# Rebalancing the front phase: per-chunk splitting of the small projection weights, the RMS sums of the second token tile, rope scratch in PSUM, and PE warm-up counts

A Trainium2 kernel in Tile, reviewed for correctness before it was run.

## The reference

~~~python
import math
import jax, jax.numpy as jnp
from jax import lax
import numpy as np
D_MODEL = 1024
BATCH = 1
SEQ = 512
DEPTH = 1
N_META = 16
BLOCK_Q = 128
RMS_EPS = 1e-6
MLA_HEADS = 16
MLA_Q_RANK = 256
MLA_KV_RANK = 128
MLA_NOPE_DIM = 64
MLA_ROPE_DIM = 32
MLA_V_DIM = 64
MLA_WIDTH = MLA_HEADS * MLA_V_DIM
MLA_SCALE = 1.0 / math.sqrt(MLA_NOPE_DIM + MLA_ROPE_DIM)
ROPE_THETA = 10000.0
FOX_HEADS = 16
FOX_HEAD_DIM = 64
FOX_WIDTH = FOX_HEADS * FOX_HEAD_DIM
FOX_SCALE = 1.0 / math.sqrt(FOX_HEAD_DIM)
IN_SPLITS = (MLA_Q_RANK, MLA_KV_RANK, MLA_ROPE_DIM, MLA_WIDTH,
             FOX_WIDTH, FOX_WIDTH, FOX_WIDTH, FOX_HEADS, FOX_WIDTH,
             D_MODEL, D_MODEL)
IN_WIDTH = sum(IN_SPLITS)
kernel_name = 'hybrid_mla_fox_gated_merge'
def rmsnorm(x, g):
    xf = x.astype(jnp.float32)
    y = xf * lax.rsqrt(jnp.mean(xf * xf, axis=-1, keepdims=True) + RMS_EPS)
    return (y * g.astype(jnp.float32)).astype(x.dtype)
def rope(x, pos):
    half = x.shape[-1] // 2
    inv_freq = ROPE_THETA ** (-jnp.arange(half, dtype=jnp.float32) / half)
    ang = pos.astype(jnp.float32)[:, None] * inv_freq[None, :]
    cos, sin = jnp.cos(ang), jnp.sin(ang)
    x1 = x[..., :half].astype(jnp.float32)
    x2 = x[..., half:].astype(jnp.float32)
    return jnp.concatenate([x1 * cos - x2 * sin, x1 * sin + x2 * cos], axis=-1).astype(x.dtype)
def causal_block_attention(q, k, v, scale, cum=None):
    B, H, L, _ = q.shape
    n_real = L - N_META
    nb = n_real // BLOCK_Q
    key_pos = jnp.arange(L)
    def attend(qb, qpos, cq=None):
        s = jnp.einsum('bhqd,bhkd->bhqk', qb, k, preferred_element_type=jnp.float32) * scale
        if cq is not None:
            s = s + (cq[..., :, None] - cum[:, :, None, :])
        s = jnp.where(key_pos[None, :] <= qpos[:, None], s, -jnp.inf)
        p = jax.nn.softmax(s, axis=-1)
        return jnp.einsum('bhqk,bhkd->bhqd', p.astype(v.dtype), v)
    out_meta = attend(q[:, :, :N_META], key_pos[:N_META],
                      None if cum is None else cum[:, :, :N_META])
    def to_blocks(a):
        a = a[:, :, N_META:]
        a = a.reshape((B, H, nb, BLOCK_Q) + a.shape[3:])
        return jnp.moveaxis(a, 2, 0)
    xs = (to_blocks(q), key_pos[N_META:].reshape(nb, BLOCK_Q))
    if cum is not None:
        xs = xs + (to_blocks(cum),)
    out_real = lax.map(lambda args: attend(*args), xs)
    out_real = jnp.moveaxis(out_real, 0, 2).reshape(B, H, n_real, v.shape[-1])
    return jnp.concatenate([out_meta, out_real], axis=2)
def setup_inputs(seed: int = 0) -> dict:
    key = jax.random.key(seed)
    ks = jax.random.split(key, 13)
    f32 = jnp.float32
    def gain(k, n):
        return 1.0 + 0.1 * jax.random.normal(k, (DEPTH, n), f32)
    def dense(k, fan_in, fan_out):
        return jax.random.normal(k, (DEPTH, fan_in, fan_out), f32) * fan_in ** -0.5
    return {
        'x': jax.random.normal(ks[0], (BATCH, SEQ, D_MODEL), f32),
        'meta_tokens': jax.random.normal(ks[1], (N_META, D_MODEL), f32),
        'pre_norm_g': gain(ks[2], D_MODEL),
        'w_in': dense(ks[3], D_MODEL, IN_WIDTH),
        'fox_forget_b': jax.random.uniform(ks[4], (DEPTH, FOX_HEADS), f32, 1.0, 4.0),
        'mla_q_norm_g': gain(ks[5], MLA_Q_RANK),
        'mla_kv_norm_g': gain(ks[6], MLA_KV_RANK),
        'w_uq': dense(ks[7], MLA_Q_RANK, MLA_HEADS * (MLA_NOPE_DIM + MLA_ROPE_DIM)),
        'w_ukv': dense(ks[8], MLA_KV_RANK, MLA_HEADS * (MLA_NOPE_DIM + MLA_V_DIM)),
        'w_br_mla': dense(ks[9], MLA_WIDTH, D_MODEL),
        'w_br_fox': dense(ks[10], FOX_WIDTH, D_MODEL),
        'w_out': dense(ks[11], D_MODEL, D_MODEL),
        'post_norm_g': gain(ks[12], D_MODEL),
    }
def reference(x, meta_tokens, pre_norm_g, w_in, fox_forget_b, mla_q_norm_g, mla_kv_norm_g,
              w_uq, w_ukv, w_br_mla, w_br_fox, w_out, post_norm_g):
    B, S, D = x.shape
    L = S + N_META
    pos = jnp.arange(L)
    h = jnp.concatenate([jnp.broadcast_to(meta_tokens[None].astype(x.dtype), (B, N_META, D)), x], axis=1)
    split_idx = np.cumsum(IN_SPLITS)[:-1].tolist()
    def fox_heads(t):
        return t.reshape(B, L, FOX_HEADS, FOX_HEAD_DIM).transpose(0, 2, 1, 3)
    for l in range(DEPTH):
        u = rmsnorm(h, pre_norm_g[l])
        proj = u @ w_in[l]
        (cq, ckv, k_pe_raw, z_mla, fq, fk, fv, f_logit, z_fox, gate_a, gate_b) = jnp.split(proj, split_idx, axis=-1)
        q = (rmsnorm(cq, mla_q_norm_g[l]) @ w_uq[l]).reshape(B, L, MLA_HEADS, MLA_NOPE_DIM + MLA_ROPE_DIM).transpose(0, 2, 1, 3)
        kv = (rmsnorm(ckv, mla_kv_norm_g[l]) @ w_ukv[l]).reshape(B, L, MLA_HEADS, MLA_NOPE_DIM + MLA_V_DIM).transpose(0, 2, 1, 3)
        q_nope, q_pe = q[..., :MLA_NOPE_DIM], q[..., MLA_NOPE_DIM:]
        k_nope, v_mla = kv[..., :MLA_NOPE_DIM], kv[..., MLA_NOPE_DIM:]
        k_pe = rope(k_pe_raw, pos)[:, None]
        q_m = jnp.concatenate([q_nope, rope(q_pe, pos)], axis=-1)
        k_m = jnp.concatenate([k_nope, jnp.broadcast_to(k_pe, (B, MLA_HEADS, L, MLA_ROPE_DIM))], axis=-1)
        o_mla = causal_block_attention(q_m, k_m, v_mla, MLA_SCALE)
        o_mla = o_mla.transpose(0, 2, 1, 3).reshape(B, L, MLA_WIDTH)
        y_mla = (o_mla * jax.nn.silu(z_mla)) @ w_br_mla[l]
        log_f = jax.nn.log_sigmoid((f_logit + fox_forget_b[l]).astype(jnp.float32)).transpose(0, 2, 1)
        cum = jnp.cumsum(log_f, axis=-1)
        o_fox = causal_block_attention(fox_heads(fq), fox_heads(fk), fox_heads(fv), FOX_SCALE, cum)
        o_fox = o_fox.transpose(0, 2, 1, 3).reshape(B, L, FOX_WIDTH)
        y_fox = (o_fox * jax.nn.silu(z_fox)) @ w_br_fox[l]
        mixed = (jax.nn.sigmoid(gate_a) * y_mla + jax.nn.sigmoid(gate_b) * y_fox) @ w_out[l]
        h = h + rmsnorm(mixed, post_norm_g[l])
    return h[:, N_META:]
_drawn_inputs = setup_inputs
def setup_inputs(seed=0):
    import zlib
    import numpy as np
    out = dict(_drawn_inputs(seed))
    spreads = {}
    factors = {}
    for name, (base, spread) in spreads.items():
        noise = np.random.default_rng([zlib.crc32(name.encode()), seed]).standard_normal(out[name].shape)
        drawn = base * np.exp(spread * noise) if base else spread * noise
        out[name] = __import__('jax').numpy.asarray(drawn.astype(out[name].dtype))
    for name, factor in factors.items():
        out[name] = (out[name] * factor).astype(out[name].dtype)
    return out
~~~

## The kernel before

This version passed the check below.

Parts that the change does not touch are left out, as marked.

~~~python
import math
from contextlib import ExitStack, nullcontext
import numpy as np
import concourse.bass as bass
import concourse.tile as tile
from concourse import mybir
from concourse.masks import make_identity
from concourse._compat import with_exitstack
F32 = mybir.dt.float32
F32R = mybir.dt.float32r
F16 = mybir.dt.float16
BF16 = mybir.dt.bfloat16
I32 = mybir.dt.int32
AF = mybir.ActivationFunctionType
ALU = mybir.AluOpType
AX = mybir.AxisListType
PSUM = bass.MemoryType.PSUM
DRAM = bass.MemoryType.DRAM
D = 1024
S = 512
META = 16
L = S + META
NH = 16
KD = D // 128
EPS = 1e-6
R_Q = 256
R_KV = 128
NOPE = 64
ROPE = 32
HD = 64
THETA = 10000.0
O_CQ, O_ZM, O_FQ, O_FK, O_FV, O_F, O_ZF, O_GA, O_GB = 0, 416, 1440, 2464, 3488, 4512, 4528, 5552, 6576
NSM = R_Q + R_KV + ROPE + NH
SC_MLA = 1.0 / math.sqrt(NOPE + ROPE)
SC_FOX = 1.0 / math.sqrt(HD)
NEG = -1.0e30
PSCALE = 512.0
GRP = ((0, 1, 2), (3,))
SF_STEP = 272
PN_STEP = 5
HALF = 272
ROW = 64
# ... lines 43 to 45 left out
def block_kernel(ctx: ExitStack, tc: tile.TileContext, x, meta_tokens, pre_norm_g, w_in, fox_forget_b,
# ... lines 47 to 56 left out
    const = ctx.enter_context(tc.tile_pool(name="const", bufs=1))
    dram = ctx.enter_context(tc.tile_pool(name="dram", bufs=1, space=DRAM))
    ident = const.tile([128, 128], F32, tag="ident", name="ident")
    make_identity(nc, ident)
    eps_t = const.tile([128, 32], F32, tag="eps", name="eps_t")
    nc.gpsimd.memset(eps_t[:, 0:1], EPS)
    nc.gpsimd.memset(eps_t[:, 1:2], 4.0 * EPS)
    uT0 = [const.tile([128, KD, ROW + L - META], F32R, tag=n, name=n) for n in ("uTh", "uTl")]
    uTh, uTl = (t[:, :, ROW - META :] for t in uT0)
    padp = ctx.enter_context(tc.tile_pool(name="padp", bufs=1, side="right"))
    pad = padp.tile([128, 56], F32, tag="pad", name="pad")
    c_dram = dram.tile([NH, L], F32, tag="cdram", name="c_dram")
    qpe_dram = dram.tile([NH, 2, 2, 16, S], F32, tag="qpedram", name="qpe_dram")
    wp = ctx.enter_context(tc.tile_pool(name="wp", bufs=3))
    uid = [0]
    written, sums_out = [False], []
    behind, lead, exps, halved, lowered = [], [], [], {}, {}
    def dma(out, src, start=None):
        with tc.issue_after(sums_out[0]) if written[0] and sums_out else nullcontext():
            ins = (start or nc.sync.dma_start)(out=out, in_=src)
        if written[0]:
            tc.keep_in_program_order(ins)
        return ins.ins
    def mm(*a, **k):
        nc.tensor.matmul(*a, **k)
    def tps(*a):
# ... lines 83 to 85 left out
    def wload(srcs):
        uid[0] += 1
        u = uid[0]
        raw = wp.tile([128, 1024], F32, tag="wraw", name=f"wraw{u}")
# ... lines 90 to 100 left out
        return u, raw, parts, n
    low = [nc.gpsimd]
    def wsplit(ld):
        u, raw, parts, n = ld
        wh, wl = (wp.tile([128, 1024], F32R, tag=t, name=f"{t}{u}") for t in ("wh", "wl"))
        with tc.issue_after(behind[0]) if behind else nullcontext():
            nc.scalar.copy(wh[:, :n], raw[:, :n])
        split_lo(low[0], wl[:, :n], raw[:, :n], wh[:, :n])
        return [(wh[:, o : o + w], wl[:, o : o + w]) for o, w in parts]
# ... lines 110 to 121 left out
    def by_k(part, nk):
        h, l = (t.rearrange("p (k f) -> p k f", k=nk) for t in part)
        return (lambda k: h[:, k, :]), (lambda k: l[:, k, :])
    def passes(ps, wh, wl, ah, al, nk, sl):
        n = 0
        for k in range(nk):
            for w, a in ((wh, ah), (wh, al), (wl, ah)):
                mm(ps, w(k), a(k)[:, sl], start=(n == 0), stop=(n == 3 * nk - 1))
                n += 1
    thp = ctx.enter_context(tc.tile_pool(name="thp", bufs=5, side="right"))
    cctx = ExitStack()
    cqk = cctx.enter_context(tc.tile_pool(name="cqk", bufs=1))
    cTh = cqk.tile([128, 3, L], F32R, tag="cTh", name="cTh")
    cTl = cqk.tile([128, 3, L], F32R, tag="cTl", name="cTl")
    accp = ctx.enter_context(tc.tile_pool(name="accp", bufs=3, space=PSUM))
    def acc(name):
        return accp.tile([128, 512], F32, tag="acc", name=name)
    ths = {}
    def unit(name, getw, act, nk, sls, done):
        st = {}
        out = []
        def prep():
            if "w" not in st:
                st["w"] = getw()
            return True
        for i, sl in enumerate(sls):
            n = sl.stop - sl.start
            for k in range(nk):
                def fn(i=i, sl=sl, k=k, n=n):
                    if "b" not in st:
                        st["b"] = prep()
                        for load in getattr(out[0][1], "nxt", ()):
                            load()
                    if k == 0:
                        st["ps"] = acc(f"{name}{i}")
                    ps = st["ps"][:, :n]
                    (wh, wl), (ah, al) = st["w"], act(k)
                    for q, (w, a) in enumerate(((wh, ah), (wh, al), (wl, ah))):
                        mm(ps, w(k), a[:, sl], start=(k == 0 and q == 0), stop=(k == nk - 1 and q == 2))
                    if k == nk - 1:
                        done(i, ps)
# ... lines 163 to 167 left out
    REAL = [slice(META, L)]
    ALLT = [slice(0, HALF), slice(HALF, L)]
# ... lines 170 to 175 left out
    def win_w(off, i):
        return weights(lambda: [win[:, :, off + 128 * i : off + 128 * i + 128]], lambda w: by_k(w[0], KD))
    def run(steps):
        for _, fn in steps:
            fn()
    fctx = ExitStack()
    hlp = fctx.enter_context(tc.tile_pool(name="hlp", bufs=2))
    fx = fctx.enter_context(tc.tile_pool(name="fx", bufs=1))
    CT = fx.tile([128, L], F32R, tag="CT", name="CT")
    ONE = fx.tile([128, 128], F32R, tag="ONE", name="ONE")
    KP = [fx.tile([128, L], F32R, tag=n, name=n) for n in ("KPH", "KPL")]
    nc.vector.memset(f32(CT), 0.0)
    nc.vector.memset(f32(ONE), 0.0)
    for h in range(2):
        nc.vector.memset(f32(ONE[64 * h : 64 * h + 2, :]), 1.0)
    nc.gpsimd.memset(f32(KP[1]), 0.0)
    hls = {}
    def hl_done(key, n, w):
        def done(i, ps):
            if i == 0:
                hls[key] = hlp.tile([128, 2, n], F32R, tag=f"hl{key[0]}", name="hl" + "".join(map(str, key)))
# ... lines 197 to 199 left out
            with tc.high_priority(offset=30):
                halved[key, i] = nc.scalar.copy(hl[:, 0, o : o + w_], ps).ins
                lowered[key, i] = split_lo(nc.vector, hl[:, 1, o : o + w_], ps, hl[:, 0, o : o + w_]).ins
        return done
# ... lines 204 to 208 left out
    with ExitStack() as ph:
        pa = ph.enter_context(tc.tile_pool(name="pa", bufs=2))
        pa1 = ph.enter_context(tc.tile_pool(name="pa1", bufs=1))
        pal = lctx.enter_context(tc.tile_pool(name="pal", bufs=1, side="right"))
        ppt = ph.enter_context(tc.tile_pool(name="ppt", bufs=2, space=PSUM))
        pps = ph.enter_context(tc.tile_pool(name="pps", bufs=2, space=PSUM, side="right"))
        warm = pa1.tile([1, 16], F32, tag="warm", name="warm")
# ... lines 216 to 218 left out
        def load_h(t):
            pool, tag = (wp, "wraw") if t < 3 else (pa, "ht")
            hts[t] = pool.tile([128, D], F32, tag=tag, name=f"ht{t}")
            if t == 0:
                for sl in halves:
                    nc.sync.dma_start(hts[t][:, sl], x2[0:128, sl])
            elif t < 4:
                nc.sync.dma_start(hts[t], x2[128 * t : 128 * t + 128])
# ... lines 227 to 229 left out
        g8 = pa1.tile([KD, 128], F32, tag="g8", name="g8")
        nc.sync.dma_start(g8, pre_norm_g[0].rearrange("(k p) -> k p", p=128))
        gcol = pa1.tile([128, KD], F32, tag="gcol", name="gcol")
        load_h(1)
        wsh = pa1.tile([128, KD, NSM], F32R, tag="wsh", name="wsh")
        wsl = pa1.tile([128, KD, NSM], F32R, tag="wsl", name="wsl")
        wsr = []
        nsm0 = NSM - NH
        for c in range(4):
            r = pa.tile([128, 2, NSM], F32, tag="wsr", name=f"wsr{c}", bufs=4)
            nc.sync.dma_start(r[:, :, 0:nsm0], win[:, 2 * c : 2 * c + 2, 0:nsm0])
            nc.sync.dma_start(r[:, :, nsm0:], win[:, 2 * c : 2 * c + 2, O_F : O_F + NH])
            wsr.append(r)
        def small_hi(c, copy):
            return copy(wsh[:, 2 * c : 2 * c + 2, :], wsr[c])
        def small_lo(c, eng):
            cs = slice(2 * c, 2 * c + 2)
            return eng.tensor_tensor(out=wsl[:, cs, :], in0=wsr[c], in1=f32(wsh[:, cs, :]), op=ALU.subtract)
        for t in (2, 4, 3):
            load_h(t)
        gq = pa1.tile([128, R_Q + R_KV], F32, tag="gq", name="gq")
        nc.sync.dma_start(gq[:, 0:R_Q], mla_q_norm_g[0:1].broadcast_to([128, R_Q]))
        nc.sync.dma_start(gq[:, R_Q:], mla_kv_norm_g[0:1].broadcast_to([128, R_KV]))
        rt = pa1.tile([128, 5, 4, 16], F32, tag="rt", name="rt")
        nc.sync.dma_start(rt, rope_tok)
        fb = pa1.tile([NH, 1], F32, tag="fb", name="fb")
        nc.sync.dma_start(fb, fox_forget_b.rearrange("a h -> h a"))
        fa = pal.tile([NH, 3, L], F32, tag="fa", name="fa")
        nc.gpsimd.memset(fa[:, 2], 0.0)
        fT = pal.tile([NH, L], F32, tag="fT", name="fT")
        def rstd(dst, ss, n, epsc, rows, pin=lambda ins: ins):
            pin(nc.scalar.activation(dst, ss, AF.Sqrt, bias=eps_t[:rows, epsc : epsc + 1], scale=1.0 / n))
            pin(nc.vector.reciprocal(dst, dst))
        hns, sts, pts0, squared = {}, {}, {}, {}
        def squares(t, pin):
            rows = 128 if t < 4 else META
            ht = hts[t]
            hn = hns[t] = pa.tile([128, D], F32, tag="hn", name=f"hn{t}", bufs=3)
            st1 = sts[t] = pa.tile([128, 16], F32, tag="st1", name=f"st1_{t}")
            if t == 0:
                for i, sl in enumerate(halves):
                    pin(nc.scalar.activation(hn[:, sl], ht[:, sl], AF.Square, accum_out=st1[:, 2 + i : 3 + i]))
                pin(nc.vector.tensor_scalar(out=st1[:, 0:1], in0=st1[:, 2:3], scalar1=1.0 / D, scalar2=EPS, op0=ALU.mult,
                                            op1=ALU.add))
                pin(nc.scalar.activation(st1[:, 1:2], st1[:, 3:4], AF.Sqrt, bias=st1[:, 0:1], scale=1.0 / D))
                pin(nc.vector.reciprocal(st1[:, 1:2], st1[:, 1:2]))
            else:
                pin(nc.scalar.activation(hn[:rows], ht[:rows], AF.Square, accum_out=st1[:rows, 0:1]))
                rstd(st1[:rows, 1:2], st1[:rows, 0:1], D, 0, rows, pin)
        def scaled(t, pin):
            rows = 128 if t < 4 else META
            for sl in halves if t == 0 else [slice(0, D)]:
                pin(nc.vector.tensor_scalar(out=hns[t][:rows, sl], in0=hts[t][:rows, sl], scalar1=sts[t][:rows, 1:2],
                                            scalar2=None, op0=ALU.mult))
        def turn(t):
            rows = 128 if t < 4 else META
            for half in range(2):
                pt = acc(f"pt{t}_{half}").rearrange("p (a b) -> p a b", a=4) if t in (1, 4) else \
                    ppt.tile([128, 4, 128], F32, tag="pt", name=f"pt{t}_{half}")
                pts0[t, half] = pt
                for kk in range(4):
                    k = 4 * half + kk
                    tps(pt[:, kk, :rows], hns[t][:rows, 128 * k : 128 * k + 128], ident[:rows, :rows])
        def turned(t, lo, ks, pin):
            rows, d0 = (128, META + 128 * t) if t < 4 else (META, 0)
            for k in ks:
                src = pts0[t, k // 4][:, k % 4, :rows]
                hi, gk = uTh[:, k, d0 : d0 + rows], gcol[:, k : k + 1]
                if lo:
                    pin(nc.vector.scalar_tensor_tensor(out=uTl[:, k, d0 : d0 + rows], in0=src, scalar=gk, in1=f32(hi),
                                                       op0=ALU.mult, op1=ALU.subtract))
                else:
                    pin(nc.scalar.activation(hi, src, AF.Copy, scale=gk))
        def turned_all(t):
            rows, d0 = (128, META + 128 * t) if t < 4 else (META, 0)
            for half in range(2):
                um = pa.tile([128, 4, 16], F32, tag="um", name=f"um{t}_{half}")
                ks, ts = slice(4 * half, 4 * half + 4), slice(d0, d0 + rows)
                nc.vector.tensor_tensor(out=um, in0=pts0[t, half][:, :, :rows], op=ALU.mult,
                                        in1=gcol[:, ks].unsqueeze(2).broadcast_to([128, 4, rows]))
                nc.scalar.copy(uTh[:, ks, ts], um)
                split_lo(nc.vector, uTl[:, ks, ts], um, uTh[:, ks, ts])
        psms = {}
        def small(t, which, ks=range(KD)):
            d0, q0 = (META + 128 * t, 0) if t < 4 else (0, R_Q)
            if t not in psms:
                psms[t] = acc("psm4")[:, 0:NSM] if t == 4 else pps.tile([128, NSM], F32, tag="psm", name=f"psm{t}")
            ts = slice(d0, d0 + 128)
            for k in ks:
                for q, (u, w) in enumerate(((uTh, wsh), (uTl, wsh), (uTh, wsl))):
                    if q in which:
                        mm(psms[t][:, q0:], u[:, k, ts], w[:, k, q0:], start=(k == 0 and q == 0),
                           stop=(k == KD - 1 and q == 2))
        def back(t):
            rows, d0, q0 = (128, META + 128 * t, 0) if t < 4 else (META, 0, R_Q)
            psm = psms[t]
            sm = pa.tile([128, NSM], F32, tag="sm", name=f"sm{t}")
            st2 = pa.tile([128, 16], F32, tag="st2", name=f"st2_{t}")
            k0 = R_Q + R_KV
            both = [(a, b, i) for a, b, i in ((0, R_Q, 0), (R_Q, k0, 1)) if a >= q0]
            for a, b, i in both:
                squared[t] = nc.scalar.activation(sm[:rows, a:b], psm[:rows, a:b], AF.Square, scale=(b - a) ** -0.5,
                                                  accum_out=st2[:rows, i : i + 1]).ins
            tm = pa.tile([128, 2, 2, 16], F32, tag="tm", name=f"tm{t}")
            for i in range(2):
                for cs in range(2):
                    nc.vector.tensor_tensor(out=tm[:rows, i, cs], in0=psm[:rows, k0 + 16 * i : k0 + 16 * i + 16],
                                            in1=rt[:rows, t, 2 * i + cs], op=ALU.mult)
            nc.vector.tensor_tensor(out=sm[:rows, k0 : k0 + 32].rearrange("p (a b) -> p a b", a=2), in0=tm[:rows, 0],
                                    in1=tm[:rows, 1], op=ALU.add)
            rstd(st2[:rows, 2 + both[0][2] : 4], st2[:rows, both[0][2] : 2], 1, 0, rows)
            nc.scalar.copy(sm[:rows, k0 + 32 :], psm[:rows, k0 + 32 :])
            for a, b, i in both:
                nc.vector.scalar_tensor_tensor(out=sm[:rows, a:b], in0=psm[:rows, a:b], scalar=st2[:rows, 2 + i : 3 + i],
                                               in1=gq[:rows, a:b], op0=ALU.mult, op1=ALU.mult)
            return sm
        def latent(t, sm):
            rows, d0, q0 = (128, META + 128 * t, 0) if t < 4 else (META, 0, R_Q)
            k0 = R_Q + R_KV
            pc = pps.tile([128, 4, 128], F32, tag="pc", name=f"pc{t}", bufs=1)
            i0 = q0 // 128
            for i in range(i0, 3):
                tps(pc[:, i, :rows], sm[:rows, 128 * i : 128 * i + 128], ident[:rows, :rows])
            tps(pc[0 : ROPE + NH, 3, :rows], sm[:rows, k0:NSM], ident[:rows, :rows])
            ds = slice(d0, d0 + rows)
            with tc.high_priority(offset=60):
                nc.scalar.copy(cTh[:, i0:3, ds], pc[:, i0:3, :rows])
                nc.scalar.copy(KP[0][0:ROPE, ds], pc[0:ROPE, 3, :rows])
                nc.scalar.activation(fT[:, ds], pc[ROPE : ROPE + NH, 3, :rows], AF.Identity, bias=fb)
                split_lo(nc.vector, cTl[:, i0:3, ds], pc[:, i0:3, :rows], cTh[:, i0:3, ds])
                split_lo(nc.vector, KP[1][0:ROPE, ds], pc[0:ROPE, 3, :rows], KP[0][0:ROPE, ds])
        order = tc.manual_schedule(engines={mybir.EngineType.PE})
        ph.enter_context(order)
        pin = tc.keep_in_program_order
        free = lambda ins: ins
        spun = acc("spun")
        for _ in range(10):
            mm(spun, ONE, CT[:, 0:512], start=True, stop=True)
        gps = ppt.tile([128, 4, 128], F32, tag="pt", name="gps")
        tps(gps[:, 0, 0:KD], g8, ident[0:KD, 0:KD])
        squares(0, pin)
        scaled(0, pin)
        pin(nc.vector.tensor_copy(gcol, gps[:, 0, 0:KD]))
        turn(0)
        for _ in range(4):
            mm(spun, ONE, CT[:, 0:512], start=True, stop=True)
        squares(1, pin)
        scaled(1, pin)
        for c in range(3):
            pin(small_hi(c, nc.gpsimd.tensor_copy))
        turned(0, 0, range(KD), pin)
        small(0, (0,), range(2))
        turn(1)
        turned(0, 1, range(KD), pin)
        pin(small_lo(0, nc.gpsimd))
        turned(1, 0, range(KD), pin)
        turned(1, 1, range(KD), pin)
        pin(small_hi(3, nc.scalar.copy))
        small(0, (1,), range(2))
        small(0, (0, 1), range(2, 6))
        small(1, (0, 1), range(6))
        small(0, (0, 1), range(6, KD))
        small(1, (0, 1), range(6, KD))
        for c in (1, 2, 3):
            pin(small_lo(c, nc.vector))
        squares(2, pin)
        scaled(2, pin)
        squares(4, pin)
        scaled(4, pin)
        squares(3, pin)
        scaled(3, pin)
        small(0, (2,))
        sms = {0: back(0)}
        turn(2)
        turn(4)
        small(1, (2,))
        turned_all(4)
        turned(2, 0, range(KD), free)
        turned(2, 1, range(KD), free)
        sms[1] = back(1)
        three, first_half, second_half = (0, 1, 2), range(KD // 2), range(KD // 2, KD)
        small(4, three)
        sms[4] = back(4)
        latent(0, sms[0])
        turn(3)
        turned(3, 0, range(KD), free)
        turned(3, 1, range(KD), free)
        small(2, three, first_half)
        latent(1, sms[1])
        small(2, three, second_half)
        sms[2] = back(2)
        small(3, three, first_half)
        latent(4, sms[4])
        small(3, three, second_half)
        sms[3] = back(3)
        latent(2, sms[2])
# ... lines 426 to 429 left out
        nc.scalar.activation(fa[:, 0], fT, AF.Abs)
        nc.scalar.activation(fa[:, 0], fa[:, 0], AF.Exp, scale=-1.0)
        nc.scalar.activation(fa[:, 0], fa[:, 0], AF.Ln, bias=1.0)
        nc.vector.scalar_tensor_tensor(out=fa[:, 1], in0=fT, scalar=0.0, in1=fa[:, 0], op0=ALU.min, op1=ALU.subtract)
        run(qk[7:])
        with tc.issue_after(lowered[("k", 1, 0), 1]):
            nc.vector.tensor_tensor_scan(out=fa[:, 0], data0=fa[:, 1], data1=fa[:, 2], initial=0.0, op0=ALU.add,
                                         op1=ALU.add)
        ch = pal.tile([NH, 2, L], F32R, tag="ch", name="ch")
        with tc.issue_after(halved[("k", 1, 0), 1]):
            nc.scalar.activation(ch[:, 0], fa[:, 0], AF.Copy, scale=-1.0 / SC_FOX)
            nc.scalar.activation(pad[0:1, 0:1], eps_t[0:1, 0:1], AF.Exp)
        nc.vector.scalar_tensor_tensor(out=ch[:, 1], in0=fa[:, 0], scalar=-1.0 / SC_FOX, in1=f32(ch[:, 0]),
                                       op0=ALU.mult, op1=ALU.subtract)
        for i in range(2):
            for h in range(2):
                nc.sync.dma_start(f32(CT[64 * h + i : 64 * h + i + 1, :]), f32(ch[h : h + 1, i]))
        nc.gpsimd.tensor_scalar(out=fa[:, 2], in0=fa[:, 0], scalar1=-1.0 / SC_FOX, scalar2=None, op0=ALU.mult)
        sums_out.append(nc.sync.dma_start(c_dram, fa[:, 2]).ins)
    gctx = ctx.enter_context(ExitStack())
    PAIRED = [i + 4 * j for i in range(4) for j in range(2)]
    gates = [(i, 1) for i in range(KD)] + [(i, 0) for i in PAIRED]
    def gate_unit():
        i, br = gates.pop(0)
        def done(_, ps):
            ths[i, br] = thp.tile([128, L], F32, tag="th", name=f"th{i}{br}")[:, 0:S]
            nc.scalar.activation(ths[i, br], ps, AF.Tanh, scale=0.5)
        return unit(f"pg{i}{br}", win_w((O_GA, O_GB)[br], i), u_act, KD, REAL, done)
    with ExitStack() as att:
        att.enter_context(tc.manual_schedule(engines={mybir.EngineType.PE}))
        ac = att.enter_context(tc.tile_pool(name="ac", bufs=1))
        aw = att.enter_context(tc.tile_pool(name="aw", bufs=2))
        stp = att.enter_context(tc.tile_pool(name="stp", bufs=4, space=PSUM))
        ovp = att.enter_context(tc.tile_pool(name="ovp", bufs=1, space=PSUM))
        cb = [[thp.tile([128, L], F32, tag="th", name=f"cb{n}{h}") for h in range(2)] for n in "pm"]
        QP = ac.tile([128, S], F32R, tag="QP", name="QP")
        maskt = ac.tile([128, L + 16], BF16, tag="maskt", name="maskt")
        nc.gpsimd.memset(maskt, 0.0)
        nc.gpsimd.affine_select(out=maskt[:, 400:L], in_=maskt[:, 400:L], pattern=[[-1, 128]], base=0,
                                channel_multiplier=1, compare_op=ALU.is_ge, fill=NEG)
        pn = [ac.tile([128, n, 2, 128], F16, tag=f"pn{g}", name=f"pn{g}") for g, n in enumerate((17, 9))]
        ptt = ac.tile([128, 18, 512], F16, tag="pt", name="pt")
        pts = [ptt.rearrange("p (t h) c -> p h t c", h=2)[:, h] for h in range(2)]
        vh = ac.tile([128, 9, 128], F16, tag="vh", name="vh")
        vps = [ac.tile([128, 9, 128], F16, tag=f"vp{s}", name=f"vp{s}") for s in range(2)]
        nc.gpsimd.memset(vh[:, 0], 0.0)
        for b in range(4):
            nc.gpsimd.memset(pn[b // 3][:, PN_STEP * b % 15], 0.0)
        gT = []
        wuqh = wuq.rearrange("p k (h e) -> p k h e", e=NOPE + ROPE)
        def load_qp(pr):
            dma(f32(QP), qpe_dram[2 * pr : 2 * pr + 2].rearrange("h i x f s -> (h i x f) s"))
        def q_mla(pr):
# ... lines 483 to 486 left out
            def get():
                load()
                u, raw, _, _ = ld[0]
                wh, wl = (wp.tile([128, 1024], F32R, tag=t, name=f"{t}{u}") for t in ("wh", "wl"))
                cuts = [(raw[:, 0:384].rearrange("p (b e) -> p b e", e=96)[:, :, 0:NOPE], lambda t: t[:, 0:256].rearrange("p (b e) -> p b e", e=NOPE)),
                        (raw[:, 384:640].rearrange("p (h a e) -> p a h e", h=2, a=2), lambda t: t[:, 256:512].rearrange("p (a h e) -> p a h e", a=2, h=2))]
                for src, to in cuts:
                    with tc.issue_after(behind[0]) if behind else nullcontext():
                        nc.scalar.copy(to(wh), src)
                for src, to in cuts:
                    split_lo(nc.gpsimd, to(wl), src, to(wh))
                w = mw[pr] = [(wh[:, o : o + 128], wl[:, o : o + 128]) for o in range(0, 512, 128)]
                return (lambda k: w[k][0]), (lambda k: w[k][1])
            get.load = load
            halves = hl_done(("q", 0, pr), S, S)
# ... lines 502 to 506 left out
        def pe_unit(g):
# ... lines 508 to 519 left out
            w = {}
            def half(xi, ws=None):
                if ws:
                    w[0] = ws
                return (lambda k: w[0][2 * xi + k][0]), (lambda k: w[0][2 * xi + k][1])
            def srcs():
                if g:
# ... lines 527 to 529 left out
            for xi in range(2):
                get = (lambda: half(1)) if xi else weights(srcs, lambda ws: half(0, ws))
                def done(i, ps, xi=xi):
                    r0, tt = room()
                    for cs in range(2):
                        nc.vector.tensor_tensor(out=tt[:, 2 * xi + cs], in0=ps, in1=r0[:, cs], op=ALU.mult)
                out += unit(f"ppe{g}{xi}", get, cq_act, 2, REAL, done)
            def rest(x):
                tt, rr = room()[1], results(x)
                nc.gpsimd.tensor_tensor(out=tt[:, x], in0=tt[:, x], in1=tt[:, 3 - x], op=(ALU.subtract, ALU.add)[x])
                hi, lo = rr[:, 0], rr[:, 1]
                nc.gpsimd.tensor_copy(hi.bitcast(F32R), tt[:, x])
                split_lo(nc.gpsimd, lo.bitcast(F32R), tt[:, x], hi)
                if g:
                    store(x, 0, 8)
# ... lines 545 to 554 left out
        def k_mla(pr):
            return unit(f"mk{pr}", lambda: by_k(mw[pr][2], 1), ckv_act, 1, ALLT, hl_done(("k", 0, pr), L, HALF))
        vsc = {}
        def v_unit(br, pr):
            st = {}
            if br == 0:
                get = lambda: by_k(mw[pr][3], 1)
                nk, act = 1, ckv_act
            else:
                get, nk, act = win_w(O_FV, pr), KD, u_act
            def done(i, ps):
                if i == 0:
                    st["sc"] = aw.tile([128, 16], F32, tag="vsc", name=f"vsc{br}{pr}", bufs=4)
                    st["ps"] = ps
                sc = st["sc"]
                nc.vector.tensor_reduce(out=sc[:, i : i + 1], in_=ps, op=ALU.max, axis=AX.X, apply_absolute_value=True)
                if i == 0:
                    return
                nc.vector.tensor_scalar(out=sc[:, 2:3], in0=sc[:, 0:1], scalar1=sc[:, 1:2], scalar2=None, op0=ALU.max)
                nc.vector.tensor_single_scalar(out=sc[:, 2:3].bitcast(I32), in_=sc[:, 2:3].bitcast(I32),
                                               scalar=0x7F800000, op=ALU.bitwise_and)
                nc.vector.tensor_scalar(out=sc[:, 2:3], in0=sc[:, 2:3], scalar1=2.0 ** -100, scalar2=2.0 ** -14,
                                        op0=ALU.max, op1=ALU.mult)
                nc.vector.reciprocal(sc[:, 3:4], sc[:, 2:3])
                nc.gpsimd.tensor_scalar(out=sc[:, 4:5], in0=sc[:, 2:3], scalar1=0.5 / PSCALE, scalar2=None, op0=ALU.mult)
                lead = st["ps"][:, 0:META]
                nc.scalar.activation(vh[:, 0, 0:64].rearrange("p (r c) -> p r c", c=32)[:, :, 0:META],
                                     lead.unsqueeze(1).broadcast_to([128, 2, META]), AF.Copy, scale=sc[:, 3:4])
                parts = [(vh[:, 0, 64 : 64 + META], lead, vh[:, 0, 0:META])]
                for q, p in enumerate((st["ps"][:, META:], ps)):
                    p = p.rearrange("p (j c) -> p j c", c=128)
                    hi, lo = (vh[:, 4 * q + 1 : 4 * q + 5].rearrange("p (j l) c -> p j l c", l=2)[:, :, l] for l in range(2))
                    nc.scalar.activation(hi, p, AF.Copy, scale=sc[:, 3:4])
                    parts.append((lo, p, hi))
                for lo, p, hi in parts:
                    nc.vector.scalar_tensor_tensor(out=lo, in0=p, scalar=sc[:, 3:4], in1=hi, op0=ALU.mult, op1=ALU.subtract)
                vsc[br, pr] = sc[:, 4:5]
            def tr():
# ... lines 593 to 595 left out
        def z_unit(br, pr):
            def done(i, pz):
                sil = aw.tile([128, S], F32, tag="sil", name=f"sil{br}{pr}")
                with tc.high_priority(offset=60):
                    ins = nc.scalar.activation(sil, pz, AF.Tanh, scale=0.5)
                    nc.vector.scalar_tensor_tensor(out=sil, in0=sil, scalar=1.0, in1=pz, op0=ALU.add, op1=ALU.mult)
                if written[0] and not br:
                    behind.append(ins.ins)
                sils[br, pr] = sil
            return unit(f"z{br}{pr}", win_w((O_ZM, O_ZF)[br], pr), u_act, KD, REAL, done)
        def attention(br, pr):
            scale = (SC_MLA, SC_FOX)[br]
            nm_ = f"{br}{pr}"
            q, k = hls["q", br, pr], hls["k", br, pr]
            def sets(h, b, c0, w):
# ... lines 611 to 613 left out
                if br:
                    return out if pr else out + [(ONE[hs], CT[hs, ks])]
                return out + [(QP[hs, qs], KP[i][hs, ks]) for i in range(2)]
            sums, sfs = {}, {}
            exps[:] = [None, None]
            def sf_of(h, b):
                o, n = SF_STEP * (b % 3), 144 + 128 * b
                return sfs[b // 3][:, h, o : o + n]
            last_set = (4, 2 if pr else 3)[br]
            def added(h, b, c0, c1):
                if not (br and pr):
                    return [(c0, c1, maskt[:, 384 - 128 * b + c0 : 384 - 128 * b + c1])]
                d = META + 128 * b if b else 0
                return [(a, e, cb[n][h][:, a:e]) for n, a, e in ((0, c0, min(c1, d)), (1, max(c0, d), c1)) if a < e]
            def scores(g):
                banks = (((0, 0, 144, 0), (1, 0, 272, 144)), ((2, 0, 400, 0),)) if g == 0 else \
                    (((3, 0, HALF, 0),), ((3, HALF, L - HALF, 0),))
                def fn():
                    if g == 0:
                        for t in ("nb", "su", "ri"):
                            sums[t] = aw.tile([128, 2, 4], F32, tag=t, name=f"{t}{nm_}")
                    sfs[g] = aw.tile([128, 2, (2 * SF_STEP + 400, L)[g]], F32, tag=f"sf{g}", name=f"sf{nm_}{g}", bufs=1)
                    for ib, parts in enumerate(banks):
                        ps = [stp.tile([128, 512], F32, tag="st", name=f"st{nm_}{g}{ib}{h}") for h in range(2)]
                        for b, c0, w, o in parts:
                            for i, ops in enumerate(zip(*(sets(h, b, c0, w) for h in range(2)))):
                                for h, (Q, K) in enumerate(ops):
                                    mm(ps[h][:, o : o + w], Q, K, start=(i == 0), stop=(i == last_set))
                        for b, c0, w, o in parts:
                            for h in range(2):
                                nb = sums["nb"][:, h, b : b + 1]
                                for a, e, in1 in added(h, b, c0, c0 + w):
                                    with tc.high_priority(offset=100):
                                        nc.vector.tensor_tensor_reduce(
                                            out=sf_of(h, b)[:, a:e], in0=ps[h][:, o + a - c0 : o + e - c0],
                                            in1=in1, scale=-scale, scalar=3.0e38 if a == 0 else nb,
                                            op0=ALU.add, op1=ALU.min, accum_out=nb)
                    with tc.high_priority(offset=60):
# ... lines 652 to 657 left out
            def norm(g):
                def fn():
# ... lines 660 to 663 left out
                    mt = aw.tile([128, 2, nb_, META], F32, tag=f"mt{g}", name=f"mt{nm_}{g}", bufs=1)
# ... lines 665 to 687 left out
            def values():
                po = ovp.tile([128, 512], F32, tag="ov", name=f"ov{nm_}")
# ... lines 690 to 761 left out
        gpool = gctx.enter_context(tc.tile_pool(name="gpool", bufs=1, side="right"))
        gT += [gpool.tile([128, KD, S], F32, tag=n, name=n) for n in ("gT0", "gT1")]
# ... lines 764 to 826 left out
    with ExitStack() as mg:
        mg.enter_context(tc.manual_schedule(engines={mybir.EngineType.PE}))
        m1 = mg.enter_context(tc.tile_pool(name="m1", bufs=1, side="right"))
        mgg = ExitStack()
        m2 = mgg.enter_context(tc.tile_pool(name="m2", bufs=1))
        HK = KD // 2
        gh, gl = (m2.tile([128, KD, S], F32R, tag=n, name=n) for n in ("gh", "gl"))
        tb = [m1.tile([128, HK, 512], F32, tag=f"tb{n}", name=f"tb{n}") for n in range(4)]
        a1 = [m1.tile([128, HK, 256], F32R, tag=n, name=n) for n in ("a1h", "a1l")]
        a2 = [m1.tile([128, HK, S], F32R, tag=n, name=n) for n in ("a2h", "a2l")]
# ... lines 837 to 896 left out
        o1 = mg.enter_context(tc.tile_pool(name="o1", bufs=1))
        op5 = mg.enter_context(tc.tile_pool(name="op5", bufs=5, space=PSUM))
        yo, xr = (o1.tile([128, 4, D], F32, tag=n, name=n) for n in ("yo", "xr"))
        gp = o1.tile([128, D], F32, tag="gp", name="gp")
        ss = pad[:, 16:32].rearrange("p (t n) -> p t n", t=4)
        jk = op5.tile([128, 512], F32, tag="po", name="jk")
# ... lines 903 to 909 left out
        def summed(n, c):
            uid[0] += 1
            raw = tb[n][:, 2 * c : 2 * c + 2].rearrange("p k f -> p (k f)")
            return by_k(wsplit((uid[0], raw, [(0, 1024)], 1024))[0], 2)
        def block(ps, a, t0, w, c, r, first, last, cs=slice(0, 512)):
            q = 0
            for kk in range(2):
# ... lines 917 to 929 left out
        def first_sum(t, n):
            nc.vector.tensor_scalar(out=ss[:, t, 2:3], in0=ss[:, t, n : n + 1], scalar1=1.0 / D, scalar2=4.0 * EPS,
                                    op0=ALU.mult, op1=ALU.add)
        def scaled_g(t, sl, src=None):
            nc.vector.tensor_tensor(out=yo[:, t, sl], in0=yo[:, t, sl] if src is None else src, in1=gp[:, sl], op=ALU.mult)
        def finish_t(t, n, order):
# ... lines 936 to 941 left out
        X, Z = ([op5.tile([128, 512], F32, tag="po", name=f"{n}{r}") for r in range(2)] for n in "xz")
        Y = [acc(f"y{r}") for r in range(2)]
# ... lines 944 to 986 left out
_INS = ['x', 'meta_tokens', 'pre_norm_g', 'w_in', 'fox_forget_b', 'mla_q_norm_g', 'mla_kv_norm_g', 'w_uq', 'w_ukv',
        'w_br_mla', 'w_br_fox', 'w_out', 'post_norm_g']
_OUTS = [((1, S, D), 'float32')]
def _rope_tables():
# ... lines 991 to 999 left out
    pe = np.stack([np.tile(cos[META:].T, (8, 1)), np.tile(sin[META:].T, (8, 1))], axis=1)
    return {'rope_tok': tok, 'rope_pe': np.ascontiguousarray(pe)}
def kernel(**inputs):
# ... lines 1003 to 1009 left out
    for name in _INS + ['rope_tok', 'rope_pe']:
        a = np.ascontiguousarray(inputs[name] if name in inputs else tables[name])
        arrays[f"in_{name}_dram"] = a
        args.append(nc.dram_tensor(f"in_{name}_dram", a.shape, _mybir.dt.from_np(a.dtype), kind="ExternalInput").ap())
    for i, (shape, dtype) in enumerate(_OUTS):
        dt = _mybir.dt.from_np(np.dtype(dtype))
        args.append(nc.dram_tensor(f"out_{i}_dram", shape, dt, kind="ExternalOutput").ap())
# ... lines 1017 to 1021 left out
~~~

## The change

The change shortens the start of the kernel, where the token tiles are normalised, transposed and multiplied by the small columns of `w_in`. The high parts `wsh` are now made one k-chunk at a time, even chunks on GpSimd and odd chunks on ScalarE, interleaved with the `turned` copies. Token tile 1 splits its sum of squares between VectorE and ScalarE, and half of the rope products move into spare columns of the `psm` bank. The PE warm-up matmuls and the order of the first `small` passes are retuned to match.

~~~diff
--- before.py
+++ after.py
@@ -239,10 +239,10 @@
             r = pa.tile([128, 2, NSM], F32, tag="wsr", name=f"wsr{c}", bufs=4)
             nc.sync.dma_start(r[:, :, 0:nsm0], win[:, 2 * c : 2 * c + 2, 0:nsm0])
             nc.sync.dma_start(r[:, :, nsm0:], win[:, 2 * c : 2 * c + 2, O_F : O_F + NH])
             wsr.append(r)
-        def small_hi(c, copy):
-            return copy(wsh[:, 2 * c : 2 * c + 2, :], wsr[c])
+        def small_hi(k, copy):
+            return copy(wsh[:, k, :], wsr[k // 2][:, k % 2, :])
         def small_lo(c, eng):
             cs = slice(2 * c, 2 * c + 2)
             return eng.tensor_tensor(out=wsl[:, cs, :], in0=wsr[c], in1=f32(wsh[:, cs, :]), op=ALU.subtract)
         for t in (2, 4, 3):
@@ -260,18 +260,24 @@
         def rstd(dst, ss, n, epsc, rows, pin=lambda ins: ins):
             pin(nc.scalar.activation(dst, ss, AF.Sqrt, bias=eps_t[:rows, epsc : epsc + 1], scale=1.0 / n))
             pin(nc.vector.reciprocal(dst, dst))
         hns, sts, pts0, squared = {}, {}, {}, {}
-        def squares(t, pin):
+        def squares(t, pin, between=lambda: None):
             rows = 128 if t < 4 else META
             ht = hts[t]
             hn = hns[t] = pa.tile([128, D], F32, tag="hn", name=f"hn{t}", bufs=3)
             st1 = sts[t] = pa.tile([128, 16], F32, tag="st1", name=f"st1_{t}")
-            if t == 0:
+            if t < 2:
                 for i, sl in enumerate(halves):
-                    pin(nc.scalar.activation(hn[:, sl], ht[:, sl], AF.Square, accum_out=st1[:, 2 + i : 3 + i]))
+                    sums = st1[:, 2 + i : 3 + i]
+                    if t and i == 0:
+                        pin(nc.vector.tensor_tensor_reduce(out=hn[:, sl], in0=ht[:, sl], in1=ht[:, sl], scale=1.0, scalar=0.0,
+                                                           op0=ALU.mult, op1=ALU.add, accum_out=sums))
+                    else:
+                        pin(nc.scalar.activation(hn[:, sl], ht[:, sl], AF.Square, accum_out=sums))
                 pin(nc.vector.tensor_scalar(out=st1[:, 0:1], in0=st1[:, 2:3], scalar1=1.0 / D, scalar2=EPS, op0=ALU.mult,
                                             op1=ALU.add))
+                between()
                 pin(nc.scalar.activation(st1[:, 1:2], st1[:, 3:4], AF.Sqrt, bias=st1[:, 0:1], scale=1.0 / D))
                 pin(nc.vector.reciprocal(st1[:, 1:2], st1[:, 1:2]))
             else:
                 pin(nc.scalar.activation(hn[:rows], ht[:rows], AF.Square, accum_out=st1[:rows, 0:1]))
@@ -312,14 +318,14 @@
         psms = {}
         def small(t, which, ks=range(KD)):
             d0, q0 = (META + 128 * t, 0) if t < 4 else (0, R_Q)
             if t not in psms:
-                psms[t] = acc("psm4")[:, 0:NSM] if t == 4 else pps.tile([128, NSM], F32, tag="psm", name=f"psm{t}")
+                psms[t] = acc("psm4") if t == 4 else pps.tile([128, 512], F32, tag="psm", name=f"psm{t}")
             ts = slice(d0, d0 + 128)
             for k in ks:
                 for q, (u, w) in enumerate(((uTh, wsh), (uTl, wsh), (uTh, wsl))):
                     if q in which:
-                        mm(psms[t][:, q0:], u[:, k, ts], w[:, k, q0:], start=(k == 0 and q == 0),
+                        mm(psms[t][:, q0:NSM], u[:, k, ts], w[:, k, q0:], start=(k == 0 and q == 0),
                            stop=(k == KD - 1 and q == 2))
         def back(t):
             rows, d0, q0 = (128, META + 128 * t, 0) if t < 4 else (META, 0, R_Q)
             psm = psms[t]
@@ -329,17 +335,17 @@
             both = [(a, b, i) for a, b, i in ((0, R_Q, 0), (R_Q, k0, 1)) if a >= q0]
             for a, b, i in both:
                 squared[t] = nc.scalar.activation(sm[:rows, a:b], psm[:rows, a:b], AF.Square, scale=(b - a) ** -0.5,
                                                   accum_out=st2[:rows, i : i + 1]).ins
-            tm = pa.tile([128, 2, 2, 16], F32, tag="tm", name=f"tm{t}")
+            tm = [pa.tile([128, 2, 16], F32, tag="tm", name=f"tm{t}"), psm[:, NSM : NSM + 32].rearrange("p (c f) -> p c f", c=2)]
             for i in range(2):
                 for cs in range(2):
-                    nc.vector.tensor_tensor(out=tm[:rows, i, cs], in0=psm[:rows, k0 + 16 * i : k0 + 16 * i + 16],
+                    nc.vector.tensor_tensor(out=tm[i][:rows, cs], in0=psm[:rows, k0 + 16 * i : k0 + 16 * i + 16],
                                             in1=rt[:rows, t, 2 * i + cs], op=ALU.mult)
-            nc.vector.tensor_tensor(out=sm[:rows, k0 : k0 + 32].rearrange("p (a b) -> p a b", a=2), in0=tm[:rows, 0],
-                                    in1=tm[:rows, 1], op=ALU.add)
+            nc.vector.tensor_tensor(out=sm[:rows, k0 : k0 + 32].rearrange("p (a b) -> p a b", a=2), in0=tm[0][:rows],
+                                    in1=tm[1][:rows], op=ALU.add)
             rstd(st2[:rows, 2 + both[0][2] : 4], st2[:rows, both[0][2] : 2], 1, 0, rows)
-            nc.scalar.copy(sm[:rows, k0 + 32 :], psm[:rows, k0 + 32 :])
+            nc.scalar.copy(sm[:rows, k0 + 32 :], psm[:rows, k0 + 32 : NSM])
             for a, b, i in both:
                 nc.vector.scalar_tensor_tensor(out=sm[:rows, a:b], in0=psm[:rows, a:b], scalar=st2[:rows, 2 + i : 3 + i],
                                                in1=gq[:rows, a:b], op0=ALU.mult, op1=ALU.mult)
             return sm
@@ -362,33 +368,42 @@
         ph.enter_context(order)
         pin = tc.keep_in_program_order
         free = lambda ins: ins
         spun = acc("spun")
-        for _ in range(10):
-            mm(spun, ONE, CT[:, 0:512], start=True, stop=True)
+        def spin(n):
+            for _ in range(n):
+                mm(spun, ONE, CT[:, 0:512], start=True, stop=True)
+        spin(7)
         gps = ppt.tile([128, 4, 128], F32, tag="pt", name="gps")
         tps(gps[:, 0, 0:KD], g8, ident[0:KD, 0:KD])
+        spin(2)
         squares(0, pin)
         scaled(0, pin)
         pin(nc.vector.tensor_copy(gcol, gps[:, 0, 0:KD]))
         turn(0)
-        for _ in range(4):
-            mm(spun, ONE, CT[:, 0:512], start=True, stop=True)
-        squares(1, pin)
+        spin(2)
+        squares(1, pin, lambda: turned(0, 0, [0], pin))
         scaled(1, pin)
-        for c in range(3):
-            pin(small_hi(c, nc.gpsimd.tensor_copy))
-        turned(0, 0, range(KD), pin)
+        for k in range(0, KD, 2):
+            pin(small_hi(k, nc.gpsimd.tensor_copy))
+        pin(small_lo(0, nc.gpsimd))
+        turned(0, 0, (1, 2), pin)
+        pin(small_hi(1, nc.scalar.copy))
+        turned(0, 0, range(3, KD), pin)
+        pin(small_hi(3, nc.scalar.copy))
         small(0, (0,), range(2))
         turn(1)
         turned(0, 1, range(KD), pin)
-        pin(small_lo(0, nc.gpsimd))
-        turned(1, 0, range(KD), pin)
+        turned(1, 0, range(4), pin)
+        pin(small_hi(5, nc.scalar.copy))
+        turned(1, 0, range(4, KD), pin)
+        pin(small_hi(7, nc.scalar.copy))
         turned(1, 1, range(KD), pin)
-        pin(small_hi(3, nc.scalar.copy))
         small(0, (1,), range(2))
-        small(0, (0, 1), range(2, 6))
-        small(1, (0, 1), range(6))
+        small(0, (0, 1), range(2, 4))
+        small(1, (0, 1), range(2))
+        small(0, (0, 1), range(4, 6))
+        small(1, (0, 1), range(2, 6))
         small(0, (0, 1), range(6, KD))
         small(1, (0, 1), range(6, KD))
         for c in (1, 2, 3):
             pin(small_lo(c, nc.vector))
~~~

## The check

The check is the build for the chip, then a run in the instruction-level simulator with its race detector on. The run must end, and the outputs must be finite and agree with the reference within bounds. The ways it can end:

A. it passes
B. a data race: two accesses to the same memory (SBUF, PSUM or DRAM) that nothing orders, a PSUM bank conflict among them
C. a semaphore race: a wait that different increments can meet, or an increment or clear that is not ordered with a wait and can change what the wait sees
D. deadlock or hang: instructions wait on each other for ever, whether the build finds the cycle, the simulator stops, or the run times out
E. NaN or inf turns up in an output or on the way
F. wrong values: finite, but they differ from the reference by more than the check allows
G. a read of memory that was never written or still holds another tile's data, or an access out of bounds
H. the build refuses the kernel: no space, an operand or instruction that the hardware rules do not allow, or a check of the builder such as low-precision accumulation
I. the chip stops the program with an error

## The review, before the run

**Least trusted place: `pin(small_lo(0, nc.gpsimd))` against the new `small_hi`.**

- `small_hi(k, copy)` now writes only one chunk, `wsh[:, k, :]`. `small_lo(c, eng)` still handles a pair: `cs = slice(2 * c, 2 * c + 2)`, reading `f32(wsh[:, cs, :])`. For c = 0 it therefore reads chunks 0 and 1.
- The order in the code is:
  - `for k in range(0, KD, 2): pin(small_hi(k, nc.gpsimd.tensor_copy))`, which writes chunks 0, 2, 4 and 6;
  - `pin(small_lo(0, nc.gpsimd))`;
  - `turned(0, 0, (1, 2), pin)`;
  - `pin(small_hi(1, nc.scalar.copy))`.
- Chunk 1 of `wsh` has no writer before `small_lo(0)`. In the old code `small_hi(0)` filled both chunks first, and `small_lo(0)` came later still.
- Tile derives dependencies from trace order. It sees a read of `wsh[:, 1, :]` followed by a write, so it makes the ScalarE copy wait for the GpSimd subtract. The wrong order is enforced, so no timing can rescue it. Because the order is enforced, the race detector has nothing to report.
- `wsh` is a `bufs=1` tile in `pa1`. In the shown code nothing else writes it, and no earlier pool is shown closing beneath it. The 432 columns of chunk 1 are therefore never-written SBUF, which the simulator holds as NaN.
- `wsl[:, 1, :]` becomes `wsr - NaN`. `small(0, (2,))` would multiply it into `psm0`, and then into every latent.
- The other pairs are safe. `small_lo(c, nc.vector)` for c = 1, 2, 3 follows `small_hi(3)`, `small_hi(5)` and `small_hi(7)` in the trace.

**Checked and found sound**

- High parts for PE: `small(0, (0,), range(2))` follows `small_hi(0)` and `small_hi(1)`. Chunks 2 to 7 are all written before `small(0, (0, 1), range(2, 4))` and the calls after it.
- Accumulation groups: `start` is still only at k = 0, q = 0. `psm0` and `psm1` lie in separate banks, so interleaving their groups clears nothing. `stop` stays at k = 7, q = 2.
- PSUM count: `accp` 3, `ppt` 2, `psm` 2 and `pc` 1 make 8 banks. Widening `psm` from 432 to 512 fp32 columns still takes one 2 KiB bank.
- Rope scratch: `NSM` is 432, so `psm[:, NSM : NSM + 32]` ends at 464, inside the bank. It is written in fp32 by VectorE before it is read.
  - Each product has one PSUM input (`psm`) and one SBUF input (`rt`). The final add has `tm[0]` in SBUF and `tm[1]` in PSUM. This respects the limit of one PSUM tensor input per VectorE instruction (the Trainium skill, "PSUM — Partial Sum Buffer").
  - The matmuls on that bank finish before `back(t)`, and Tile serialises accesses by different engines to the same bank within one tile, as here in `psm`.
- The copy `psm[:rows, k0 + 32 : NSM]` is now bounded to 16 columns, matching `sm`.
- `squares(1)`: column 2 receives the VectorE sum and column 3 the ScalarE sum. The bias `st1[:, 0:1]` holds sum/D + EPS, and the square root adds the second half. Algebraically this is the same mean.
- `between` runs `turned(0, 0, [0], pin)` after `turn(0)` and after `gcol` is written, so its sources exist.
- Pinned order: ScalarE waits for GpSimd at `small_hi(1)`. GpSimd waits only for DMA loads and its own copies, so there is no cycle.
- Warm-up: `spun` is written only by closed groups from initialised `ONE` and `CT`, and nothing reads it.

**Which letter.** The root is a read of bytes that were never written, at the GpSimd subtract. The same event could be reported as a NaN on the way, so E is the close alternative.

A 3%, B 2%, C 1%, D 2%, E 33%, F 3%, G 54%, H 2%, I 0%

Forecast: G.

## The result

The version read memory that it had not written, or went out of bounds.

~~~text
RuntimeError: Attempt to read data for sbuf tensor wsh_130 (id: 22) accessed memory that's partially uninitialized
~~~

## The repair

A later version passed the same check. Against the failing version:

~~~diff
--- before.py
+++ after.py
@@ -379,21 +379,21 @@
         squares(0, pin)
         scaled(0, pin)
         pin(nc.vector.tensor_copy(gcol, gps[:, 0, 0:KD]))
         turn(0)
         spin(2)
         squares(1, pin, lambda: turned(0, 0, [0], pin))
         scaled(1, pin)
         for k in range(0, KD, 2):
             pin(small_hi(k, nc.gpsimd.tensor_copy))
-        pin(small_lo(0, nc.gpsimd))
         turned(0, 0, (1, 2), pin)
         pin(small_hi(1, nc.scalar.copy))
+        pin(small_lo(0, nc.gpsimd))
         turned(0, 0, range(3, KD), pin)
         pin(small_hi(3, nc.scalar.copy))
         small(0, (0,), range(2))
         turn(1)
         turned(0, 1, range(KD), pin)
         turned(1, 0, range(4), pin)
         pin(small_hi(5, nc.scalar.copy))
         turned(1, 0, range(4, KD), pin)
         pin(small_hi(7, nc.scalar.copy))
~~~

## Why

The fault is an order of lines. The change rewrote `small_hi` to fill one k-chunk:

`return copy(wsh[:, k, :], wsr[k // 2][:, k % 2, :])`

It left `small_lo` working on a pair, with `cs = slice(2 * c, 2 * c + 2)`. So `small_lo(0, ...)` needs both `small_hi(0)` and `small_hi(1)` before it.

In the failing version the code order is:

1. `for k in range(0, KD, 2): pin(small_hi(k, nc.gpsimd.tensor_copy))`, which writes chunks 0, 2, 4 and 6.
2. `pin(small_lo(0, nc.gpsimd))`, which reads `f32(wsh[:, cs, :])` with `cs` covering chunks 0 and 1.
3. `turned(0, 0, (1, 2), pin)`.
4. `pin(small_hi(1, nc.scalar.copy))`, the only writer of chunk 1.

Tile tracks dependencies in the order in which the code issues instructions. It sees step 2 as a read of chunk 1 and step 4 as a later write, so it makes the write wait for the read. The read therefore always comes first, and there is no unordered pair for the race detector to report.

The subtract reads 2 × 432 columns per partition, because `NSM` is 256 + 128 + 32 + 16 = 432. The 432 of chunk 0 are written and the 432 of chunk 1 are not. That fits "partially uninitialized" on `wsh_130`. The simulator stopped at that read, so no NaN had to travel to an output.

The other pairs hold. `small_lo(c, nc.vector)` for c = 1, 2, 3 comes after `small_hi(3)`, `small_hi(5)` and `small_hi(7)`. The `small` calls on PE also follow the writers of the chunks that they read.

The repair moves one line: `pin(small_lo(0, nc.gpsimd))` now stands directly after `pin(small_hi(1, nc.scalar.copy))`. The lines it passes over, `turned(0, 0, (1, 2), pin)` and the copy of chunk 1, issue on ScalarE. Each engine's own sequence in the code is therefore the same as before: GpSimd still does four copies and then the subtract. What changes is the direction of the dependency on chunk 1. It was a write waiting for a read, and it is now a GpSimd read waiting for a ScalarE write.

This cures the fault and does not merely silence the check. The subtract now reads the values that it was meant to read, and the repaired version passed the whole check, its comparison with the reference included. GpSimd now waits for ScalarE there, and the passing run shows that this closes no cycle.

The rest of the change stayed in the repaired version and passed. That covers the rope scratch `psm[:, NSM : NSM + 32]`, the wider `psm` tile, the split sum of squares in `squares(1, ...)`, the `between` hook, the `spin` counts and the new order of the `small` passes. None of it has a part in this failure.

The message names the tensor but neither the instruction nor the chunk. The one-line repair settles both. Whether the change makes the kernel faster is not shown.

## On a chip

It would do harm on a chip too: the order is fixed by the code, so `wsl[:, 1, :]` would become `wsr` minus whatever that SBUF held, and the `small` passes would multiply it into every token tile; nothing in the printed code checks for it. If those bytes happened to be zero, for example, the low part would be the whole weight and chunk 1 would count about twice. This rests on the code; what the SBUF would hold on a chip is not shown, and no chip run is shown.

## The review in hindsight

The review named the cause and the letter. The deciding step was to set the new width of `small_hi`, one chunk, beside the unchanged width of `small_lo`, two chunks, and then to list the writers of `wsh` in trace order up to `pin(small_lo(0, nc.gpsimd))`. It also saw that Tile would enforce the wrong order, which ruled out a race report.

It left 33% on E, on the view that the event could be reported as a NaN on the way. The run shows that the simulator refuses such a read at the subtract itself, before a NaN can travel on; the code alone did not settle which of the two reports would come. The places that it called sound, among them the rope scratch in PSUM and the split sum of squares, passed unchanged in the repaired version, except the pinned order, where the repair turned round the wait between GpSimd and ScalarE on chunk 1.

## What to carry to other kernels

When a change makes a producer finer-grained, list every consumer that still works at the old grain, and check that all of its pieces are issued above it in the code. Under Tile the order of the code decides whether a pair is a read after a write or a write after a read, so a consumer issued too early is made to run too early and no race is reported. When pieces move to different engines, check the code order across those engines; the order within each engine can look right in both the faulty and the repaired version.
